# A change to a kernel

A Trainium2 kernel in Tile. Each change is traced through the code before it is run; then its result is given, and at the end why.

## The inputs

From the reference program:

~~~python
D_MODEL = 1024
BATCH = 1
SEQ = 256
DEPTH = 4
N_MIXERS = 3
MEM_LEN = 256
BLOCK = 128
ROPE_THETA = 10000.0
NEG = -1e30
LN_EPS = 1e-5
RMS_EPS = 1e-6
A_HEADS = 16
A_KV_HEADS = 4
A_HEAD_DIM = 64
A_WINDOW = 128
LRU_WIDTH = D_MODEL
LRU_BLOCKS = 4
LRU_BLOCK_W = LRU_WIDTH // LRU_BLOCKS
LRU_CONV = 4
LRU_C = 8.0
C_HEADS = 8
C_NOPE = 128
C_ROPE = 64
C_V = 128
C_Q_RANK = 384
C_KV_RANK = 256
X_HEADS = 4
X_HEAD_DIM = D_MODEL // X_HEADS
D_FF = 2816
FFN_CONV = 3
ALPHA = (2.0 * DEPTH) ** 0.25
BETA = (8.0 * DEPTH) ** -0.25
N_A = (DEPTH + 2) // 3
N_B = (DEPTH + 1) // 3
N_C = DEPTH // 3
DEPTH_2 = 1
PLE_DIM = 256
EPS = 1e-6
RET_HEADS = 4
RET_QK_DIM = 256
RET_V_DIM = 512
RET_CHUNK = 128
RET_ROPE_BASE = 10000.0
DIL_GROUPS = ((128, 1), (512, 4), (2048, 16))
DIL_SLOTS = 8
DIL_HEAD_DIM = 64
DIL_BLOCK = 128
ROPE_THETA_2 = 500000.0
ROPE_DIM = DIL_HEAD_DIM // 4
D_FF_2 = 4 * D_MODEL
RET_QK_W = RET_HEADS * RET_QK_DIM
RET_V_W = RET_HEADS * RET_V_DIM
def setup_inputs(seed=0):
    out = dict(first_inputs(seed))
    for name, value in second_inputs(seed + 1).items():
        if name != "x":
            out[name + "_2"] = value
    return out
def setup_inputs(seed=0):
    import zlib
    import numpy as np
    out = dict(_drawn_inputs(seed))
    spreads = {}
    factors = {'a_sinks': 4.031,
     'b_conv_b': 6.298,
     'b_b_rgate': 8.0,
     'b_b_igate': 8.0,
     'c_q_norm': 8.0,
     'c_kv_norm': 8.0,
     'f_conv_b': 8.0,
     'b_gate_2': 8.0,
     'g_post_mix_2': 4.082,
     'g_pre_mlp_2': 13.184,
     'g_post_mlp_2': 19.523,
     'g_pre_ple_2': 33.207,
     'b_ple_gate_2': 64.0,
     'g_post_ple_2': 25.633}
    for name, (base, spread) in spreads.items():
        noise = np.random.default_rng([zlib.crc32(name.encode()), seed]).standard_normal(out[name].shape)
        drawn = base * np.exp(spread * noise) if base else spread * noise
        out[name] = __import__('jax').numpy.asarray(drawn.astype(out[name].dtype))
    for name, factor in factors.items():
        out[name] = (out[name] * factor).astype(out[name].dtype)
    return out
~~~

## The kernel

This version passes the check below. Parts that the changes do not touch are left out, as marked.

~~~python
import math
from contextlib import ExitStack
import numpy as np
import concourse.bass as bass
import concourse.tile as tile
from concourse import mybir
from concourse.masks import make_identity
from concourse._compat import with_exitstack
F32 = mybir.dt.float32
F32R = mybir.dt.float32r
I32 = mybir.dt.int32
AF = mybir.ActivationFunctionType
ALU = mybir.AluOpType
AX = mybir.AxisListType.X
P = 128
D = 1024
T = 256
NT = 2
KD = D // P
DEPTH = 4
ALPHA = (2.0 * DEPTH) ** 0.25
LN_EPS = 1e-5
RMS_EPS = 1e-6
DFF = 2816
NFT = DFF // P
NEG = -1e30
GELU_A = 0.044715
GELU_S = math.sqrt(2.0 / math.pi)
TWO_PI = 2.0 * math.pi
def _parts(v, n, bits=12):
    out = []
    for _ in range(n):
        e = math.floor(math.log2(abs(v)))
        q = 2.0 ** (e - bits + 1)
        p = math.floor(v / q) * q
        out.append(p)
        v -= p
    return out
PI_PARTS = _parts(TWO_PI, 3)
PI_PARTS[2] = float(np.float32(TWO_PI - PI_PARTS[0] - PI_PARTS[1]))
LAG = 8
PIECE = 512
SPLIT = (2, 3)
SPLIT2 = (1, 1)
S_BUFS = {"e": 4, "q": 3, "p": 3, "pT": 4, "o": 1}
PS_BUFS = {"acc": 2, "po": 1, "tq": 1, "sc": 2, "tr": 2}
def col(n):
    return slice(n * 512, n * 512 + 512)
def tok(t):
    return slice(t * P, (t + 1) * P)
class Cols:
    def __init__(self, net, src, K, ncol):
        self.net, self.src, self.K, self.ncol = net, src, K, ncol
        self.kpu = 1024 // ncol
        self.kpr = 2 * self.kpu
        self.got, self.raws = {}, {}
    def load(self, k, pieces=1):
        net, ncol = self.net, self.ncol
        k0 = k // self.kpr * self.kpr
        if k0 not in self.raws:
            n = min(self.kpr, self.K - k0)
            r = self.raws[k0] = net.raw.tile([P, 2048], F32, tag="raw", name=net.nm("raw"))
            src = self.src(k0, n)
            dst = r[:, : n * ncol]
            if len(src.shape) == 3:
                dst, m = dst.rearrange("p (a n) -> p a n", a=n), n // pieces
                for x in range(0, n, m):
                    net.nc.sync.dma_start(dst[:, x : x + m], src[:, x : x + m])
            else:
                dst = dst.rearrange("p (a g n) -> p a g n", a=n, g=src.shape[2])
                for g in range(src.shape[2]):
                    net.nc.sync.dma_start(dst[:, :, g], src[:, :, g])
        return self.raws[k0], k0
    def get(self, k):
        if k not in self.got:
            net, ncol = self.net, self.ncol
            r, k0 = self.load(k)
# ... lines 78 to 86 left out
                    self.got[k0 + u + i] = (h[:, c], l[:, c])
        return self.got[k]
class Cat:
    def __init__(self, tiles):
        self.tiles = tiles
    def __getitem__(self, ix):
        a, k, b = ix
        return self.tiles[k // 4][a, k % 4, b]
class Skew:
    def __init__(self, depth=1):
        self.depth, self.todo = depth, []
    def unit(self, first, second):
        first()
        if len(self.todo) == self.depth:
            self.pop()
        self.todo.append([second])
    def then(self, f):
        self.todo[-1].append(f)
    def pop(self):
        for f in self.todo.pop(0):
            f()
    def flush(self):
        while self.todo:
            self.pop()
class Net:
    def __init__(self, ctx, tc, I, out, stop=None):
        self.ctx, self.tc, self.I, self.out, self.stop = ctx, tc, I, out, stop
        self.nc = tc.nc
        self.cnt = 0
        self.phase = "start"
    def nm(self, s):
        self.cnt += 1
        return f"{self.phase}.{s}_{self.cnt}"
    def pool(self, name, bufs, ctx=None, **kw):
        return (ctx or self.ctx).enter_context(self.tc.tile_pool(name=name, bufs=bufs, **kw))
    def s(self, tag, shape, dt=F32):
        return self.sp.tile([P] + list(shape), dt, tag=tag, name=self.nm(tag), bufs=S_BUFS[tag])
    def tiny(self, tag, shape):
        return self.tp.tile([P] + list(shape), F32, tag=tag, name=self.nm(tag))
    def wtile(self):
        return (self.wp.tile([P, 1024], F32R, tag="wh", name=self.nm("wh")),
                self.wp.tile([P, 1024], F32R, tag="wl", name=self.nm("wl")))
    def ps(self, tag, shape=(512,)):
        return self.pp.tile([P] + list(shape), F32, tag=tag, name=self.nm(tag), bufs=PS_BUFS[tag])
    def accs(self, t):
        return [self.ps("po"), self.ps("tq")] if t else [self.ps("acc"), self.ps("acc")]
    def vec(self, src, tag, pool=None):
        t = (pool or self.gb).tile([P, D], F32, tag=tag, name=self.nm("vec"))
        self.nc.sync.dma_start(t[:, : src.shape[0]], src.partition_broadcast(P))
        return t
    def split(self, src, hi, lo):
        self.nc.scalar.activation(hi, src, AF.Copy)
        self.nc.vector.tensor_sub(lo, src, hi.bitcast(F32))
    def cols(self, W, c0, ncol, K=KD):
        Wr = W.rearrange("(a p) n -> p a n", p=P)
        return Cols(self, lambda k0, n: Wr[:, k0 : k0 + n, c0 : c0 + ncol], K, ncol)
    def mm_nat(self, ps, Th, Tl, k, t, w, start, stop, csel=None):
        wh, wl = w
        if csel is not None:
            wh, wl = csel(wh), csel(wl)
        mm = self.nc.tensor.matmul
        mm(ps, Th[:, k, tok(t)], wh, start=start, stop=False)
        mm(ps, Th[:, k, tok(t)], wl, start=False, stop=False)
        mm(ps, Tl[:, k, tok(t)], wh, start=False, stop=stop)
    def mm_T(self, ps, w, cs, rh, rl, start, stop):
        wh, wl = w
        mm = self.nc.tensor.matmul
        mm(ps, wh[:, cs], rh, start=start, stop=False)
        mm(ps, wh[:, cs], rl, start=False, stop=False)
        mm(ps, wl[:, cs], rh, start=False, stop=stop)
    def proj_nat(self, ps, Th, Tl, t, cols, csel=None):
        for k in range(cols.K):
            self.mm_nat(ps, Th, Tl, k, t, cols.get(k), k == 0, k == cols.K - 1, csel)
    def proj_T(self, ps, cols, c0, Th, Tl):
        for k in range(cols.K):
            self.mm_T(ps, cols.get(k), slice(c0, c0 + P), Th[:, k, :], Tl[:, k, :], k == 0, k == cols.K - 1)
    def transp(self, src, n=4, tag="tr"):
        ps = self.ps(tag, (n, P))
        for j in range(n):
            self.nc.tensor.transpose(ps[:, j], src[:, j * P : (j + 1) * P], self.ident)
        return ps
    def T_split(self, src, hi, lo, n=4):
        self.split(self.transp(src, n), hi, lo)
    def rsqrt(self, v, n, eps):
        r = self.tiny("rs0", [1])
        self.nc.vector.tensor_scalar(r, v, 1.0 / n, eps, ALU.mult, ALU.add)
        o = self.tiny("rs1", [1])
        self.nc.gpsimd.tensor_tensor(o, r, self.mhalf, ALU.pow)
        return o
    def to_xT(self, t, n, src):
        sl = (slice(None), slice(4 * n, 4 * n + 4), tok(t))
        self.T_split(src, self.xTh[sl], self.xTl[sl])
    def new_xT(self):
        self.xTh = self.xp.tile([P, KD, T], F32R, tag="xTh", name=self.nm("xTh"))
        self.xTl = self.xp.tile([P, KD, T], F32R, tag="xTl", name=self.nm("xTl"))
    def new_oT(self):
        return (self.op.tile([P, KD, T], F32R, tag="oTh", name=self.nm("oTh")),
                self.op.tile([P, KD, T], F32R, tag="oTl", name=self.nm("oTl")))
    def ln(self, t, ps, g, b, xT=True):
        nc = self.nc
        x = self.x[t]
# ... lines 188 to 200 left out
    def steps(self, K, lag, split):
        def kn(t):
            m = K - split[t]
            return [(t, k, n) for k in range(m) for n in range(2)] + [(t, k, n) for n in range(2) for k in range(m, K)]
        a, b = kn(0), kn(1)
        out, i = a[: 2 * lag], 0
        for i in range(2 * K):
            out += a[2 * lag + i : 2 * lag + i + 1] + b[i : i + 1]
        return out
    def out_proj(self, cols, Th, Tl, tail, lag=LAG, split=SPLIT):
        K = cols.K
        acc, left = {}, [2 * K, 2 * K]
        for t, k, n in self.steps(K, min(lag, K), split):
            if t not in acc:
                acc[t] = self.accs(t)
            self.mm_nat(acc[t][n], Th, Tl, k, t, cols.get(k), k == 0, k == K - 1, lambda a: a[:, col(n)])
            left[t] -= 1
            if not left[t]:
                tail(t, acc[t])
    def ln_tail(self, i, j, xT=True):
        g = self.vec(self.I["ln_g"][i, j], "g")
        b = self.vec(self.I["ln_b"][i, j], "b")
        made = []
        def tail(t, ps):
            if not made and xT:
                self.new_xT()
                made.append(1)
            self.ln(t, ps, g, b, xT)
        return tail
    def setup(self):
        nc, I = self.nc, self.I
        self.const = self.pool("const", 1)
        self.raw = self.pool("raw", 3)
        self.wp = self.pool("w", 8)
        self.xp = self.pool("x", 1)
        self.gb = self.pool("gb", 1)
# ... lines 237 to 239 left out
        self.ident = self.const.tile([P, P], F32, name="ident")
        make_identity(nc, self.ident)
        self.mhalf = self.const.tile([P, 1], F32, name="mhalf")
        nc.vector.memset(self.mhalf, -0.5)
        self.x = [self.xp.tile([P, D], F32, tag=f"x{t}", name=f"x{t}") for t in range(NT)]
# ... lines 245 to 249 left out
        self.first.load(4)
        self.new_xT()
        self.x_xT(0)
    def x_xT(self, t):
        for n in range(2):
            self.to_xT(t, n, self.x[t][:, col(n)])
    def memkv(self, mp):
        nc, I = self.nc, self.I
        mT = [Cat([mp.tile([P, 4, T], F32R, tag=t, name=self.nm("memT")) for t in tags])
              for tags in (("kT", "mT1"), ("mT2", "mT3"))]
        for t in range(NT):
            for n in range(2):
                m = self.s("e", [512])
                nc.sync.dma_start(m, I["mem"][0, tok(t), col(n)])
                sl = (slice(None), slice(0, 4), tok(t))
                self.split(self.transp(m, 4, "tq"), mT[0].tiles[n][sl], mT[1].tiles[n][sl])
        self.memk = self.memp.tile([P, KD, T], F32, name="memk")
        self.memv = self.memp.tile([P, 2, D], F32, name="memv")
        W = I["mem_w_kv"]
        for p in range(4):
            w = self.cols(W, p * 256, 256)
            for j in range(2):
                ps = self.ps("acc", (T,))
                self.proj_T(ps, w, j * P, *mT)
                nc.scalar.activation(self.memk[:, 2 * p + j], ps, AF.Copy)
        for n in range(2):
            w = self.cols(W, D + n * 512, 512)
            for t in range(NT):
                ps = self.ps("acc")
                self.proj_nat(ps, *mT, t, w)
                nc.scalar.activation(self.memv[:, t, col(n)], ps, AF.Copy)
    def cross(self, i):
        nc, I = self.nc, self.I
        oTh, oTl = self.new_oT()
        ws = [self.cols(I["x_w_q"][i], n * 512, 512) for n in range(2)]
        sc = 256.0 ** -0.5
        def query(t, n):
            ps = self.ps("acc")
            self.proj_nat(ps, self.xTh, self.xTl, t, ws[n])
            q = self.s("e", [512])
            nc.scalar.activation(q, ps, AF.Copy)
            pt = self.transp(q, 4, "tq")
            qT = self.s("q", [4, P])
            nc.vector.tensor_copy(qT, pt)
            return qT
        def attn(t, n, qT):
            p = self.s("p", [2, T])
            def scores():
                pss = self.ps("sc", (2, T))
                for h in range(2):
                    for k in range(2):
                        nc.tensor.matmul(pss[:, h], qT[:, 2 * h + k], self.memk[:, 4 * n + 2 * h + k],
                                         start=k == 0, stop=k == 1)
                nm = self.tiny("nm", [2])
                nc.vector.tensor_reduce(nm, pss, AX, ALU.max)
                nc.vector.tensor_scalar_mul(nm, nm, -sc)
                sm = self.tiny("den", [2])
                for h in range(2):
                    nc.scalar.activation(p[:, h], pss[:, h], AF.Exp, bias=nm[:, h : h + 1], scale=sc,
                                         accum_out=sm[:, h : h + 1])
                rs = self.tiny("rd", [2])
                nc.vector.reciprocal(rs, sm)
                for h in range(2):
                    nc.vector.tensor_scalar_mul(p[:, h], p[:, h], rs[:, h : h + 1])
            def values():
                pT = self.s("pT", [2, 2, P])
                pt = self.transp(p.rearrange("p a n -> p (a n)"))
                nc.scalar.activation(pT.rearrange("p a b n -> p (a b) n"), pt, AF.Copy)
                po = self.ps("po", (4, P))
                for h in range(2):
                    for dt in range(2):
                        for m in range(2):
                            c = (2 * n + h) * 256 + dt * P
                            nc.tensor.matmul(po[:, 2 * h + dt], self.memv[:, m, c : c + P], pT[:, h, m],
                                             start=m == 0, stop=m == 1)
                sl = (slice(None), slice(4 * n, 4 * n + 4), tok(t))
                self.split(po, oTh[sl], oTl[sl])
            return scores, values
        sk = Skew()
        todo = [(t, n) for t in range(NT) for n in range(2)]
        qs = [query(*todo[0])]
        for x, tn in enumerate(todo):
            if x + 1 < len(todo):
                qs.append(query(*todo[x + 1]))
            sk.unit(*attn(*tn, qs[x]))
        sk.flush()
        self.phase += "o"
        self.out_proj(self.cols(I["x_w_o"][i], 0, D), oTh, oTl, self.ln_tail(i, 1))
    def ffn_cols(self, i):
        nc, I = self.nc, self.I
        rows = self.s("p", [4, P])
        for k in range(3):
            nc.sync.dma_start(rows[:44, k], I["f_conv_w"][i, k].rearrange("(f p) -> f p", p=P))
        nc.sync.dma_start(rows[:44, 3], I["f_conv_b"][i].rearrange("(f p) -> f p", p=P))
        ps = self.ps("tr", (4, 44))
        for k in range(4):
            nc.tensor.transpose(ps[:, k], rows[:44, k], self.ident[:44, :44])
        c = self.rp.tile([P, 4, 44], F32, tag="cols", name=self.nm("cols"))
        nc.vector.tensor_copy(c, ps)
        return c
    def nat_chunk(self, ws, t, dst, func=AF.Copy):
        out = []
        for w in ws:
            ps = self.ps("acc")
            self.proj_nat(ps, self.xTh, self.xTl, t, w)
            a = dst[:, len(out)]
            self.nc.scalar.activation(a, ps, func)
            out.append(a)
        return out
    def ffn(self, i, cc, pool):
        nc, I = self.nc, self.I
        W = I["f_w_up"][i]
        NPR = NFT // 2
        acc = {}
        def conv(ps, b, p):
            hc = self.s("e", [2, T])
            for j in range(2):
                f = b * NFT + 2 * p + j
                nc.scalar.activation(hc[:, j], ps[j], AF.Identity, bias=cc[:, 3, f : f + 1], scale=cc[:, 2, f : f + 1])
                for s in (1, 2):
                    nc.vector.scalar_tensor_tensor(hc[:, j, s:], ps[j][:, : T - s], cc[:, 2 - s, f : f + 1],
                                                   hc[:, j, s:], ALU.mult, ALU.add)
            return hc
        def glu(g, u):
            th = self.s("p", [2, T])
            nc.scalar.activation(th, g, AF.Tanh, scale=0.5)
            nc.vector.scalar_tensor_tensor(g, th, 1.0, g, ALU.add, ALU.mult)
            nc.vector.scalar_tensor_tensor(u, g, 0.5, u, ALU.mult, ALU.mult)
            hi, lo = self.s("q", [2, T], F32R), self.s("pT", [2, T], F32R)
            self.split(u, hi, lo)
            return hi, lo
        def up(p):
            gu = []
            for b in range(2):
                w = self.cols(W, b * DFF + p * 256, 256)
                pss = []
                for j in range(2):
                    ps = self.ps(("sc", "tr")[j], (T,))
                    self.proj_T(ps, w, j * P, self.xTh, self.xTl)
                    pss.append(ps)
                gu.append(conv(pss, b, p))
            return glu(*gu)
        def nat_up(nat, p):
            gu = []
            for b in range(2):
                ps = self.ps(("sc", "tr")[b], (2, T))
                for t in range(NT):
                    for j in range(2):
                        c = (2 * p + j) * P
                        nc.tensor.transpose(ps[:, j, tok(t)], nat[t][b][:, c : c + P], self.ident)
                gu.append(conv([ps[:, 0], ps[:, 1]], b, p))
            return glu(*gu)
        def down(p, w, hl, t):
            if p == 0:
                acc[t] = self.accs(t)
            for j in range(2):
                k = 2 * p + j
                for n in range(2):
                    self.mm_nat(acc[t][n], *hl, j, t, w.get(j), k == 0, k == NFT - 1, lambda a, n=n: a[:, col(n)])
        def wdown(p):
            return self.cols(I["f_w_down"][i, p * 256 : (p + 1) * 256], 0, D, 2)
        LAST = 3 if i < DEPTH - 1 else 4
        hl = {}
        def flush(p):
            if p < NPR - LAST:
                w = wdown(p)
                for t in range(NT):
                    down(p, w, hl[p], t)
        with self.tc.tile_pool(name=f"nat{i}", bufs=1) as np_:
            ws = [self.cols(W, b * DFF, 512) for b in range(2)]
            nat = [self.nat_chunk(ws, t, np_.tile([P, 2, 512], F32, name=self.nm("nat"))) for t in range(NT)]
# ... lines 421 to 428 left out
            def tail(t, ps):
                lnt(t, ps)
                if t == 0:
                    self.new_xT()
                self.pre_norm(t, g)
        flush(0)
        flush(2)
        for p in range(4, NPR):
            hl[p] = up(p)
            flush(1 if p == 4 else p - 2)
        flush(NPR - 2)
        flush(NPR - 1)
        self.down_end(acc, [wdown(p) for p in range(NPR - LAST, NPR)], [hl[p] for p in range(NPR - LAST, NPR)], tail)
    def down_end(self, acc, ws, hl, tail, split=SPLIT2):
        n_k = 2 * len(ws)
        left = [2 * n_k, 2 * n_k]
        for t, k, n in self.steps(n_k, n_k, split):
            self.mm_nat(acc[t][n], *hl[k // 2], k % 2, t, ws[k // 2].get(k % 2), False, k == n_k - 1,
                        lambda a: a[:, col(n)])
            left[t] -= 1
            if not left[t]:
                tail(t, acc[t])
    def rope(self, x, H, t, outs=None):
        nc = self.nc
        a, b = self.s("e", [H, 64]), self.s("e", [H, 64])
        C = self.ropeC[:, t, None, :].to_broadcast([P, H, 64])
# ... lines 455 to 464 left out
    def swa(self, j, mp):
        nc, I = self.nc, self.I
        W = I["a_w_qkv"][j]
        oTh, oTl = self.new_oT()
        sinks = mp.tile([P, 16], F32, tag="sinks", name=self.nm("sinks"))
        nc.sync.dma_start(sinks, I["a_sinks"][j].partition_broadcast(P))
        kT = mp.tile([P, 4, T], F32, tag="kT", name=self.nm("kT"))
        v = mp.tile([P, 2, 256], F32, tag="v", name=self.nm("v"))
        wkv = self.cols(W, 1024, 512) if j else self.first
        wq = [self.cols(W, n * 512, 512) for n in range(2)]
        def kv(t):
            ps = self.ps("acc")
            self.proj_nat(ps, self.xTh, self.xTl, t, wkv)
            nc.scalar.activation(v[:, t], ps[:, 256:512], AF.Copy)
            kd = self.s("q", [4, 2, 64])
            self.rope(ps[:, 0:256].rearrange("p (h d) -> p h d", d=64), 4, t, [kd[:, :, 0], kd[:, :, 1]])
            pt = self.transp(kd.rearrange("p a b d -> p (a b d)"), 4, "tq")
            nc.scalar.activation(kT[:, :, tok(t)], pt, AF.Copy)
        def q(t, c):
            ps = self.ps("acc")
            self.proj_nat(ps, self.xTh, self.xTl, t, wq[c])
            r = self.rope(ps.rearrange("p (h d) -> p h d", d=64), 8, t)
            qT = self.s("q", [4, P])
            nc.scalar.activation(qT, self.transp(r.rearrange("p h d -> p (h d)"), 4, "tq"), AF.Copy)
            return qT
        sk = Skew()
        def attn(t, c, qT):
            nk = (t + 1) * P
            nh = 512 // nk
            nkt = t + 1
            mask = self.mask[:, 256 - nk : 256]
            den = self.tiny("den", [4, 2])
            nm = self.tiny("nm", [4, 2])
            snk = sinks[:, 8 * c : 8 * c + 8].rearrange("p (a b) -> p a b", b=2)
            po = []
            def group(i0, par):
                r0 = 64 * par
                sm = self.s("p", [nh, nk])
                def scores():
                    ps = self.ps("sc", (nh, nk))
                    for x in range(nh):
                        g = (8 * c + 2 * (i0 + x)) // 4
                        nc.tensor.matmul(ps[:, x], qT[r0 : r0 + 64, i0 + x, :], kT[r0 : r0 + 64, g, :nk],
                                         start=True, stop=True)
                    nc.vector.scalar_tensor_tensor(sm, ps, 0.125, mask[:, None, :].to_broadcast([P, nh, nk]),
                                                   ALU.mult, ALU.add)
                    mx = self.tiny("mx", [nh])
                    nc.vector.tensor_reduce(mx, sm, AX, ALU.max)
                    nmx = nm[:, i0 : i0 + nh, par]
                    nc.vector.tensor_tensor(mx, mx, snk[:, i0 : i0 + nh, par], ALU.max)
                    nc.vector.tensor_scalar_mul(nmx, mx, -1.0)
                    for x in range(nh):
                        nc.scalar.activation(sm[:, x], sm[:, x], AF.Exp, bias=nm[:, i0 + x, par : par + 1],
                                             accum_out=den[:, i0 + x, par : par + 1])
                def values():
                    if not po:
                        po.append(self.ps("po", (8, 64)))
                    pT = self.s("pT", [nh, nkt, P])
                    pt = self.transp(sm.rearrange("p a n -> p (a n)"))
                    nc.scalar.activation(pT.rearrange("p a b n -> p (a b) n"), pt, AF.Copy)
                    for x in range(nh):
                        h = 2 * (i0 + x) + par
                        g = (8 * c + h) // 4
                        for kt in range(nkt):
                            nc.tensor.matmul(po[0][:, h], pT[:, x, kt], v[:, kt, g * 64 : g * 64 + 64],
                                             start=kt == 0, stop=kt == nkt - 1)
                return scores, values
            def finish():
                es = self.tiny("es", [4, 2])
                nc.vector.tensor_add(es, nm, snk)
                nc.scalar.activation(es, es, AF.Exp)
                nc.vector.tensor_add(den, den, es)
                rd = self.tiny("rd", [8])
                nc.vector.reciprocal(rd, den.rearrange("p a b -> p (a b)"))
                o = self.s("o", [8, 64])
                nc.vector.tensor_mul(o, po[0], rd[:, :, None].to_broadcast([P, 8, 64]))
                sl = (slice(None), slice(4 * c, 4 * c + 4), tok(t))
                self.T_split(o.rearrange("p h d -> p (h d)"), oTh[sl], oTl[sl])
            for i0 in range(0, 4, nh):
                for par in range(2):
                    sk.unit(*group(i0, par))
            sk.then(finish)
        kv(0)
        if j:
            q00 = q(0, 0)
            kv(1)
        else:
            self.x_xT(1)
            kv(1)
            q00 = q(0, 0)
        attn(0, 0, q00)
        q01 = q(0, 1)
        attn(0, 1, q01)
        q10 = q(1, 0)
        attn(1, 0, q10)
        q11 = q(1, 1)
        attn(1, 1, q11)
        sk.flush()
        return oTh, oTl
    def lru(self, j, mp):
        nc, I = self.nc, self.I
        rows = self.s("p", [P])
        vecs = [I["b_conv_w"][j, k] for k in range(4)] + [I[n][j] for n in ("b_conv_b", "b_b_rgate", "b_b_igate", "b_lambda")]
        for n, v in enumerate(vecs):
            nc.sync.dma_start(rows[8 * n : 8 * n + 8], v.rearrange("(f p) -> f p", p=P))
        psr = self.ps("tr", (64,))
        nc.tensor.transpose(psr, rows[:64], self.ident[:64, :64])
        cc = mp.tile([P, 8, 8], F32, name=self.nm("cc"))
        nc.vector.tensor_copy(cc.rearrange("p a b -> p (a b)"), psr)
        half = mp.tile([P, 2, 8], F32, name=self.nm("half"))
        nc.vector.tensor_scalar_mul(half, cc[:, 5:7], 0.5)
        lam = cc[:, 7]
        c4, e = mp.tile([P, 8], F32, name=self.nm("c4")), self.tiny("es", [8])
# ... lines 578 to 585 left out
        u = mp.tile([P, 8, T], F32, name=self.nm("u"))
        uh, ul = self.new_oT()
        W = I["b_w_in"][j]
        ws = [self.cols(W, D + n * 512, 512) for n in range(2)]
        nat = [self.nat_chunk(ws, t, mp.tile([P, 2, 512], F32, tag="am"[t], name=self.nm("nat"))) for t in range(NT)]
# ... lines 591 to 603 left out
        def gate_w(name):
            Wg = I[name][j].rearrange("h (a p) n -> p (h a) n", p=P)
            return Cols(self, lambda k0, n: Wg[:, k0 : k0 + n], 8, 256)
        wr, wi = gate_w("b_w_rgate"), gate_w("b_w_igate")
        am = {}
        def gates(hb):
            if hb % 2 == 0:
                am[hb // 2] = [mp.tile([P, 4, T], F32, tag=n, name=self.nm(n)) for n in "am"]
# ... lines 612 to 630 left out
        def scan(x):
            a, m = am[x]
            m2 = m.rearrange("p a n -> p (a n)")
            nc.scalar.activation(m2, m2, AF.Sqrt, scale=-1.0)
            for y in range(2):
                uf = u[:, 4 * x + 2 * y : 4 * x + 2 * y + 2]
                mf = m[:, 2 * y : 2 * y + 2]
                nc.vector.scalar_tensor_tensor(mf, uf, 0.5, mf, ALU.mult, ALU.mult)
                for z in range(2):
                    nc.vector.tensor_tensor_scan(uf[:, z], a[:, 2 * y + z], mf[:, z], 0.0, ALU.mult, ALU.add)
        def gelu(p):
            w = self.cols(W, p * 256, 256)
            ps = self.ps(("acc", "po", "acc", "tq")[p], (2, T))
            for q in range(2):
                self.proj_T(ps[:, q], w, q * P, self.xTh, self.xTl)
            g = self.s("e", [2, T])
            nc.scalar.activation(g, ps, AF.Square)
            nc.vector.scalar_tensor_tensor(g, g, 1.0 / GELU_A, ps, ALU.add, ALU.mult)
            nc.scalar.activation(g, g, AF.Tanh, scale=GELU_S * GELU_A)
            nc.vector.scalar_tensor_tensor(g, g, 1.0, ps, ALU.add, ALU.mult)
            return g
# ... lines 652 to 666 left out
    def mla(self, j, mp):
        nc, I = self.nc, self.I
# ... lines 669 to 671 left out
        cq = mp.tile([P, 2, 3, T], F32R, name=self.nm("cq"))
        ckv = mp.tile([P, 2, 2, T], F32R, name=self.nm("ckv"))
        krT = mp.tile([P, T], F32, name=self.nm("krT"))
# ... lines 675 to 689 left out
        v = self.xp.tile([P, 2, D], F32, tag="xTh", name=self.nm("v"))
# ... lines 691 to 693 left out
        def shared(hf):
            wq = self.cols(Wq, hf * 768, 768, 3)
            wkv = self.cols(Wkv, hf * 1024, 1024, 2)
            qrT = mp.tile([P, 2, 2, P], F32, tag="qrT", name=self.nm("qrT"), bufs=1)
# ... lines 698 to 708 left out
        def head(hl, wq, wkv):
            ps = self.ps("acc", (2, T))
            self.proj_T(ps[:, 0], wq, hl * 192, cq[:, 0], cq[:, 1])
            self.proj_T(ps[:, 1], wkv, hl * 256, ckv[:, 0], ckv[:, 1])
            qk = self.s("q", [2, T])
            nc.scalar.activation(qk, ps, AF.Copy)
            return qk
        def attn(h, qk, qrT):
            hl = h % 4
            r0 = 64 * (hl % 2)
            p = self.s("p", [384])
            def scores():
                pss = self.ps("sc", (384,))
                for t in range(NT):
                    o = pss[:, t * P : t * P + (t + 1) * P]
                    nk = (t + 1) * P
                    nc.tensor.matmul(o, qk[:, 0, tok(t)], qk[:, 1, :nk], start=True, stop=False)
                    nc.tensor.matmul(o, qrT[r0 : r0 + 64, t, hl // 2], krT[r0 : r0 + 64, :nk], start=False, stop=True)
                nc.vector.scalar_tensor_tensor(p, pss, sc, self.mask[:, 128:512], ALU.mult, ALU.add)
                nm, den, rd = (self.tiny(x, [2]) for x in ("nm", "den", "rd"))
                cs = [slice(t * P, t * P + (t + 1) * P) for t in range(NT)]
                for t in range(NT):
                    nc.vector.tensor_reduce(nm[:, t : t + 1], p[:, cs[t]], AX, ALU.max)
                nc.vector.tensor_scalar_mul(nm, nm, -1.0)
                for t in range(NT):
                    nc.scalar.activation(p[:, cs[t]], p[:, cs[t]], AF.Exp, bias=nm[:, t : t + 1],
                                         accum_out=den[:, t : t + 1])
                nc.vector.reciprocal(rd, den)
                for t in range(NT):
                    nc.vector.tensor_scalar_mul(p[:, cs[t]], p[:, cs[t]], rd[:, t : t + 1])
            def values():
                pT = self.s("pT", [3, P])
                nc.scalar.activation(pT, self.transp(p, 3), AF.Copy)
                pT2 = pT.rearrange("p a n -> p (a n)")
                po = self.ps("po", (T,))
                nc.tensor.matmul(po, v[:, 0, h * P : (h + 1) * P], pT2[:, 0:256], start=True, stop=False)
                nc.tensor.matmul(po[:, P:], v[:, 1, h * P : (h + 1) * P], pT2[:, 256:384], start=False, stop=True)
                self.split(po, oTh[:, h], oTl[:, h])
            return scores, values
        sk = Skew()
        ready = []
        for hf in range(2):
            wq, wkv, qrT = shared(hf)
            for hl in range(4):
                ready.append((4 * hf + hl, head(hl, wq, wkv), qrT))
                if len(ready) > 1:
                    sk.unit(*attn(*ready.pop(0)))
        sk.unit(*attn(*ready.pop(0)))
        sk.flush()
        return oTh, oTl
    def block1(self):
        I = self.I
        n = 0
        with ExitStack() as c2:
# ... lines 763 to 766 left out
            self.ropeC = cp.tile([P, 2, 64], F32, name="ropeC")
            self.ropeS = cp.tile([P, 2, 64], F32, name="ropeS")
            self.mask = cp.tile([P, 512], F32, name="mask")
            for t, nme in ((self.ropeC, "rope_c"), (self.ropeS, "rope_s"), (self.mask, "mask")):
                self.nc.sync.dma_start(t, I[nme])
            for i in range(DEPTH):
                kind, j = i % 3, i // 3
                self.phase = f"b{i}" + ("swa", "lru", "mla")[kind]
                with self.tc.tile_pool(name=f"m{i}", bufs=1) as mp:
                    oT = (self.swa, self.lru, self.mla)[kind](j, mp)
                    if i == 0:
                        self.phase = "memkv"
                        self.memkv(mp)
                self.phase = f"b{i}mo"
                W = I[("a_w_o", "b_w_o", "c_w_o")[kind]][j]
                self.out_proj(self.cols(W, 0, D), *oT, self.ln_tail(i, 0))
                n += 1
                if n == self.stop:
                    return True
                self.phase = f"b{i}x"
                cc = self.ffn_cols(i)
                self.cross(i)
                n += 1
                if n == self.stop:
                    return True
                if i == DEPTH - 1:
                    self.phase = "ang"
                    self.cp = self.pool("c2", 1, side="right")
                    self.angles()
                self.phase = f"b{i}f"
                with self.tc.tile_pool(name=f"pre{i}", bufs=1) as pool:
                    self.ffn(i, cc, pool)
                n += 1
                if n == self.stop:
                    return True
    def row_rsqrt(self, parts, n):
        ss = self.tiny("ss", [2])
        for i, a in enumerate(parts):
            junk = self.s("p", [512])
            self.nc.scalar.activation(junk, a, AF.Square, accum_out=ss[:, i : i + 1])
        v, o = self.tiny("rs0", [2]), self.tiny("rs1", [1])
        self.nc.vector.tensor_scalar(v[:, 0:1], ss[:, 0:1], 1.0 / n, RMS_EPS, ALU.mult, ALU.add)
        self.nc.vector.scalar_tensor_tensor(v[:, 1:2], ss[:, 1:2], 1.0 / n, v[:, 0:1], ALU.mult, ALU.add)
        self.nc.gpsimd.tensor_tensor(o, v[:, 1:2], self.mhalf, ALU.pow)
        return o
    def pre_norm(self, t, g):
        x = self.x[t]
        r = self.row_rsqrt([x[:, col(0)], x[:, col(1)]], D)
        for n in range(2):
            u = self.s("pT", [512])
            self.nc.vector.scalar_tensor_tensor(u, x[:, col(n)], r, g[:, col(n)], ALU.mult, ALU.mult)
            self.to_xT(t, n, u)
    def post_norm(self, t, ps, g):
        x = self.x[t]
        us = [self.s("pT", [512]) for _ in range(2)]
        r = self.row_rsqrt(ps, D)
        for n in range(2):
            self.nc.vector.tensor_mul(us[n], ps[n], g[:, col(n)])
        for n in range(2):
            self.nc.vector.scalar_tensor_tensor(x[:, col(n)], us[n], r, x[:, col(n)], ALU.mult, ALU.add)
    def norms_tail(self, post, pre):
        gp = self.vec(self.I[post][0], "g")
        gn = self.vec(self.I[pre][0], "b")
        made = []
        def tail(t, ps):
            if not made:
                self.new_xT()
                made.append(1)
            self.post_norm(t, ps, gp)
            self.pre_norm(t, gn)
        return tail
    def angles(self):
        nc, I = self.nc, self.I
        NA = T + 16
        pb = self.s("e", [T], I32)
        nc.sync.dma_start(pb, I["positions_2"][0].partition_broadcast(P))
        pc = self.cp.tile([P, 2], I32, name="posc")
        for t in range(NT):
            nc.sync.dma_start(pc[:, t : t + 1], I["positions_2"][0, tok(t)].unsqueeze(1))
        fr = self.cp.tile([P, 9], F32, name="freqs")
# ... lines 847 to 857 left out
        def nearest(o, a, m):
            nc.vector.tensor_scalar(o, a, 1.0 / TWO_PI, m, ALU.mult, ALU.add)
            nc.vector.tensor_scalar_add(o, o, -m)
        def less(k, part, a):
            nc.vector.scalar_tensor_tensor(r, k, -part, a, ALU.mult, ALU.add)
# ... lines 863 to 873 left out
        self.sin = self.cp.tile([P, NA], F32, name="sin")
        self.cos = self.cp.tile([P, NA], F32, name="cos")
        nc.scalar.activation(self.sin, r, AF.Sin)
        nc.scalar.activation(self.cos, ab, AF.Sin, bias=hp, scale=-1.0)
        self.dC = self.cp.tile([P, 2, 2, 8], F32, name="dC")
        self.dS = self.cp.tile([P, 2, 2, 8], F32, name="dS")
# ... lines 880 to 884 left out
    def b2(self, tag, shape):
        return self.bp.tile([P] + list(shape), F32, tag=tag, name=self.nm(tag))
    def o4(self, tag="o"):
        b = {"o": 2, "ya": 1}[tag]
        return (self.op.tile([P, 4, T], F32R, tag=tag + "h", name=self.nm(tag + "h"), bufs=b),
                self.op.tile([P, 4, T], F32R, tag=tag + "l", name=self.nm(tag + "l"), bufs=b))
    def dil_proj(self, sp):
        nc = self.nc
        W = self.I["w_in_2"][0]
        def cols(c0):
            Wr = W[:, c0 : c0 + 1536].rearrange("(a p) (g s n) -> p a g s n", p=P, g=3, s=4)
            return Cols(self, lambda k0, n: Wr[:, k0 : k0 + n, :, sp, :], KD, 384)
        kT, qT, v = self.b2("B", [3, T]), self.b2("C", [3, T]), self.b2("A", [2, 384])
# ... lines 898 to 914 left out
        for t in range(NT):
            ps = self.ps("acc", (384,))
            self.proj_nat(ps, self.xTh, self.xTl, t, wv)
            nc.scalar.activation(v[:, t], ps, AF.Copy)
        return qT, kT, v
    def dil_attn(self, sp, qkv, yh, yl, sk):
        nc = self.nc
        qT, kT, v = qkv
        def tile(t):
            nkt = t + 1
            nk = nkt * P
            parts = ((0, 1, 2),) if t == 0 else ((0, 1), (2,))
            den = self.tiny("den", [2, 2])
            po = []
            def slot(h):
                r0 = 64 * h
                sms = []
                def scores():
                    mxs = self.tiny("mx", [2])
                    for i, gs in enumerate(parts):
                        ps = self.ps("sc", (len(gs), nk))
                        for x, g in enumerate(gs):
                            nc.tensor.matmul(ps[:, x], qT[r0 : r0 + 64, g, tok(t)], kT[r0 : r0 + 64, g, :nk],
                                             start=True, stop=True)
                        sm = self.s("p", [len(gs), nk])
                        nc.vector.scalar_tensor_tensor(sm, ps, 0.125, self.dmask[:, gs[0] : gs[-1] + 1, T - nk :],
                                                       ALU.mult, ALU.add)
                        sms.append(sm.rearrange("p g n -> p (g n)"))
                        nc.vector.tensor_reduce(mxs[:, i : i + 1], sms[i], AX, ALU.max)
                    nm = self.tiny("nm", [1])
                    if t:
                        nc.vector.tensor_tensor(mxs[:, 0:1], mxs[:, 0:1], mxs[:, 1:2], ALU.max)
                    nc.vector.tensor_scalar_mul(nm, mxs[:, 0:1], -1.0)
                    for i in range(len(parts)):
                        nc.scalar.activation(sms[i], sms[i], AF.Exp, bias=nm, accum_out=den[:, h, i : i + 1])
                def values():
                    if not po:
                        po.append(self.ps("po", (2, 64)))
                    m = 0
                    for i, gs in enumerate(parts):
                        n = len(gs) * nkt
                        pT = self.s("pT", [n, P])
                        nc.scalar.activation(pT, self.transp(sms[i], n), AF.Copy)
                        for x in range(n):
                            g, kt = gs[x // nkt], x % nkt
                            nc.tensor.matmul(po[0][:, h], pT[:, x], v[:, kt, g * P + r0 : g * P + r0 + 64],
                                             start=m == 0, stop=m == 3 * nkt - 1)
                            m += 1
                return scores, values
            def finish():
                rd = self.tiny("rd", [2])
                if t:
                    nc.vector.tensor_add(den[:, :, 0], den[:, :, 0], den[:, :, 1])
                nc.vector.reciprocal(rd, den[:, :, 0])
                o = self.s("o", [2, 64])
                nc.vector.tensor_mul(o, po[0], rd[:, :, None].to_broadcast([P, 2, 64]))
                pt = self.transp(o.rearrange("p h d -> p (h d)"), 1)
                self.split(pt[:, 0], yh[:, sp, tok(t)], yl[:, sp, tok(t)])
            for h in range(2):
                sk.unit(*slot(h))
            sk.then(finish)
        for t in range(NT):
            tile(t)
    def gate_proj(self, c0, b, tag, ptag):
        nc = self.nc
        sg = [self.b2(tag, [D]) for _ in range(NT)]
        for n in range(2):
            w = self.cols(self.I["w_in_2"][0], c0 + n * 512, 512)
            bb = self.s("o", [512])
            nc.sync.dma_start(bb, b[col(n)].partition_broadcast(P))
            for t in range(NT):
                ps = self.ps(ptag)
                self.proj_nat(ps, self.xTh, self.xTl, t, w)
                o = sg[t][:, col(n)]
                nc.vector.tensor_add(o, ps, bb)
                nc.scalar.activation(o, o, AF.Tanh, scale=0.5)
        return sg
    def ret_proj(self, h):
        nc = self.nc
        W = self.I["w_in_2"][0]
        out = []
        for c0, tag in ((0, "C"), (1024, "D")):
# ... lines 997 to 1001 left out
            C = self.cos[:, None, :T].to_broadcast([P, 2, T])
            S = self.sin[:, :T]
# ... lines 1004 to 1023 left out
    def ret_attn(self, h, q, k, v, sg):
# ... lines 1025 to 1030 left out
        for x in range(2):
            nc.tensor.matmul(ps[:, 256:384], k[:, x, P:T], q[:, x, P:T], start=x == 0, stop=x == 1)
        st = self.s("pT", [384])
        nc.vector.tensor_mul(st, ps, dec)
        yh, yl = self.o4()
# ... lines 1036 to 1050 left out
        nc, I = self.nc, self.I
        ya = self.o4("ya")
        sk = Skew()
# ... lines 1054 to 1060 left out
        def ret_out(h, y, w, t):
            if h == 0:
                acc[t] = self.accs(t)
            for k in range(4):
                for n in range(2):
                    self.mm_nat(acc[t][n], *y, k, t, w.get(k), h == 0 and k == 0, h == 3 and k == 3,
                                lambda a, n=n: a[:, col(n)])
        self.phase = "rp0"
# ... lines 1069 to 1081 left out
        self.phase = "gr"
        sgr = self.gate_proj(10752, I["b_gate_2"][0, 0], "A", "sc")
        self.phase = "ro3"
# ... lines 1085 to 1089 left out
        self.phase = "ga"
        sga = self.gate_proj(11776, I["b_gate_2"][0, 1], "B", "sc")
        mT = [self.o4(), self.o4()]
        def mixed(t, ps):
            for n in range(2):
                g = sga[t][:, col(n)]
                nc.vector.scalar_tensor_tensor(g, g, 1.0, ps[n], ALU.add, ALU.mult)
                nc.vector.tensor_add(g, g, sgr[t][:, col(n)])
                pt = self.transp(g)
                hi, lo = mT[n][0][:, :, tok(t)], mT[n][1][:, :, tok(t)]
                nc.scalar.activation(hi, pt, AF.Copy, scale=0.5)
                nc.vector.scalar_tensor_tensor(lo, pt, 0.5, hi.bitcast(F32), ALU.mult, ALU.subtract)
        self.phase = "do"
        self.out_proj(self.cols(I["w_dil_out_2"][0], 0, D, 4), *ya, mixed)
        self.phase = "wo"
# ... lines 1105 to 1107 left out
        nc, I = self.nc, self.I
        pT = self.s("q", [2, T], F32R), self.s("pT", [2, T], F32R)
# ... lines 1110 to 1121 left out
    def mlp(self):
        nc, I = self.nc, self.I
        W = I["w_up_2"][0]
        acc = {}
        NPR = 16
        def up(p):
            w = self.cols(W, p * 256, 256)
            ps = self.ps(("sc", "tr")[p % 2], (2, T))
            for j in range(2):
                self.proj_T(ps[:, j], w, j * P, self.xTh, self.xTl)
            r, r2 = self.s("e", [2, T]), self.s("p", [2, T])
            nc.vector.tensor_scalar_max(r, ps, 0.0)
            nc.vector.tensor_mul(r2, r, r)
            hi, lo = self.s("q", [2, T], F32R), self.s("pT", [2, T], F32R)
            self.split(r2, hi, lo)
            return hi, lo
        def nat_up(nat, p):
            ps = self.ps(("sc", "tr")[p % 2], (2, T))
            for t in range(NT):
                for j in range(2):
                    c = (2 * (p % 2) + j) * P
                    nc.tensor.transpose(ps[:, j, tok(t)], nat[t][p // 2][:, c : c + P], self.ident)
            r2 = self.s("p", [2, T])
            nc.scalar.activation(r2, ps, AF.Square)
            hi, lo = self.s("q", [2, T], F32R), self.s("pT", [2, T], F32R)
            self.split(r2, hi, lo)
            return hi, lo
        def down(p, w, hl, t):
            if p == 0:
                acc[t] = self.accs(t)
            for j in range(2):
                for n in range(2):
                    self.mm_nat(acc[t][n], *hl, j, t, w.get(j), p == 0 and j == 0, p == NPR - 1 and j == 1,
                                lambda a, n=n: a[:, col(n)])
        def wdown(p):
            return self.cols(I["w_down_2"][0, p * 256 : (p + 1) * 256], 0, D, 2)
        LAST = 4
        hl = {}
        def flush(p):
            if p < NPR - LAST:
                w = wdown(p)
                for t in range(NT):
                    down(p, w, hl[p], t)
# ... lines 1165 to 1182 left out
        nc, I = self.nc, self.I
        ws = [self.cols(I["w_ple_gate_2"][0], n * 512, 512) for n in range(2)]
        gp = self.vec(I["g_post_ple_2"][0], "g")
        bb = self.vec(I["b_ple_gate_2"][0], "b")
# ... lines 1187 to 1207 left out
    def block2(self):
        with ExitStack() as c2:
            self.bp = self.pool("b", 2, c2)
            self.op = self.pool("o2", 1, c2)
            self.dmask = self.cp.tile([P, 3, T], F32, name="dmask")
# ... lines 1213 to 1222 left out
    def finish(self):
        for t in range(NT):
            self.nc.sync.dma_start(self.out[0, tok(t), :], self.x[t])
@with_exitstack
def kernel_body(ctx: ExitStack, tc: tile.TileContext, I, out, stop=None):
    net = Net(ctx, tc, I, out, stop)
    net.setup()
    if net.block1():
        net.finish()
    else:
        net.block2()
def _consts():
# ... lines 1235 to 1237 left out
    def nat(a):
        return np.ascontiguousarray(a.reshape(2, P, -1).transpose(1, 0, 2)).astype(np.float32)
# ... lines 1240 to 1253 left out
    return {
        "dil_mask": np.stack(dil, 1).astype(f32),
        "decay": dec.astype(f32),
        "freqs": np.concatenate([rinv[:, None], np.tile(dfr[None, :], (P, 1))], 1).astype(f32),
# ... lines 1258 to 1261 left out
_INS = [
# ... lines 1263 to 1269 left out
def kernel(**inputs):
# ... lines 1271 to 1276 left out
    for name, a in given.items():
        arrays[f"in_{name}_dram"] = a
        args[name] = nc.dram_tensor(f"in_{name}_dram", a.shape, mybir.dt.from_np(a.dtype), kind="ExternalInput").ap()
    out = nc.dram_tensor("out_0_dram", (1, T, D), F32, kind="ExternalOutput").ap()
# ... lines 1281 to 1285 left out
~~~

## The check

Each version is built for the chip and then run in the instruction-level simulator with its race detector on. The run must end, and the outputs must be finite and agree with the reference within bounds. A version can fail by a data race, a semaphore race, a deadlock, NaN or inf, wrong values, a read of memory that it has not written, or a refusal by the build. The simulator fills memory that was never written with NaN and refuses most reads of bytes that still belong to an earlier tile. Tile gives a tile its slot at its first write; tiles of one tag take their slots in the order in which the code first writes them, while other ready work may be reordered; a deadlock over slots is found when the kernel is built.

## Change 1, to the kernel above

~~~diff
--- before.py
+++ after.py
@@ -42,7 +42,7 @@
 PIECE = 512
 SPLIT = (2, 3)
 SPLIT2 = (1, 1)
-S_BUFS = {"e": 4, "q": 3, "p": 3, "pT": 4, "o": 1}
+S_BUFS = {"e": 4, "q": 3, "p": 3, "pT": 4}
 PS_BUFS = {"acc": 2, "po": 1, "tq": 1, "sc": 2, "tr": 2}
 def col(n):
     return slice(n * 512, n * 512 + 512)
@@ -93,18 +93,22 @@
         a, k, b = ix
         return self.tiles[k // 4][a, k % 4, b]
 class Skew:
-    def __init__(self, depth=1):
-        self.depth, self.todo = depth, []
+    def __init__(self, fill=()):
+        self.todo, self.fill = [], iter(fill)
     def unit(self, first, second):
         first()
-        if len(self.todo) == self.depth:
-            self.pop()
+        next(self.fill, None)
+        self.flush()
         self.todo.append([second])
     def then(self, f):
         self.todo[-1].append(f)
     def pop(self):
         for f in self.todo.pop(0):
             f()
+    def rest(self):
+        self.flush()
+        for _ in self.fill:
+            pass
     def flush(self):
         while self.todo:
             self.pop()
@@ -256,13 +260,14 @@
     def memkv(self, mp):
         nc, I = self.nc, self.I
         mT = [Cat([mp.tile([P, 4, T], F32R, tag=t, name=self.nm("memT")) for t in tags])
-              for tags in (("kT", "mT1"), ("mT2", "mT3"))]
+              for tags in (("mT0", "mT1"), ("mT2", "mT3"))]
         for t in range(NT):
             for n in range(2):
                 m = self.s("e", [512])
                 nc.sync.dma_start(m, I["mem"][0, tok(t), col(n)])
                 sl = (slice(None), slice(0, 4), tok(t))
                 self.split(self.transp(m, 4, "tq"), mT[0].tiles[n][sl], mT[1].tiles[n][sl])
+            yield
         self.memk = self.memp.tile([P, KD, T], F32, name="memk")
         self.memv = self.memp.tile([P, 2, D], F32, name="memv")
         W = I["mem_w_kv"]
@@ -272,12 +277,14 @@
                 ps = self.ps("acc", (T,))
                 self.proj_T(ps, w, j * P, *mT)
                 nc.scalar.activation(self.memk[:, 2 * p + j], ps, AF.Copy)
+            yield
         for n in range(2):
             w = self.cols(W, D + n * 512, 512)
             for t in range(NT):
                 ps = self.ps("acc")
                 self.proj_nat(ps, *mT, t, w)
                 nc.scalar.activation(self.memv[:, t, col(n)], ps, AF.Copy)
+                yield
     def cross(self, i):
         nc, I = self.nc, self.I
         oTh, oTl = self.new_oT()
@@ -487,7 +494,7 @@
             qT = self.s("q", [4, P])
             nc.scalar.activation(qT, self.transp(r.rearrange("p h d -> p (h d)"), 4, "tq"), AF.Copy)
             return qT
-        sk = Skew()
+        sk = Skew(() if j else self.memkv(mp))
         def attn(t, c, qT):
             nk = (t + 1) * P
             nh = 512 // nk
@@ -536,7 +543,7 @@
                 nc.vector.tensor_add(den, den, es)
                 rd = self.tiny("rd", [8])
                 nc.vector.reciprocal(rd, den.rearrange("p a b -> p (a b)"))
-                o = self.s("o", [8, 64])
+                o = self.s("q", [8, 64])
                 nc.vector.tensor_mul(o, po[0], rd[:, :, None].to_broadcast([P, 8, 64]))
                 sl = (slice(None), slice(4 * c, 4 * c + 4), tok(t))
                 self.T_split(o.rearrange("p h d -> p (h d)"), oTh[sl], oTl[sl])
@@ -559,7 +566,7 @@
         attn(1, 0, q10)
         q11 = q(1, 1)
         attn(1, 1, q11)
-        sk.flush()
+        sk.rest()
         return oTh, oTl
     def lru(self, j, mp):
         nc, I = self.nc, self.I
@@ -774,9 +781,6 @@
                 self.phase = f"b{i}" + ("swa", "lru", "mla")[kind]
                 with self.tc.tile_pool(name=f"m{i}", bufs=1) as mp:
                     oT = (self.swa, self.lru, self.mla)[kind](j, mp)
-                    if i == 0:
-                        self.phase = "memkv"
-                        self.memkv(mp)
                 self.phase = f"b{i}mo"
                 W = I[("a_w_o", "b_w_o", "c_w_o")[kind]][j]
                 self.out_proj(self.cols(W, 0, D), *oT, self.ln_tail(i, 0))
@@ -966,7 +970,7 @@
                 if t:
                     nc.vector.tensor_add(den[:, :, 0], den[:, :, 0], den[:, :, 1])
                 nc.vector.reciprocal(rd, den[:, :, 0])
-                o = self.s("o", [2, 64])
+                o = self.s("q", [2, 64])
                 nc.vector.tensor_mul(o, po[0], rd[:, :, None].to_broadcast([P, 2, 64]))
                 pt = self.transp(o.rearrange("p h d -> p (h d)"), 1)
                 self.split(pt[:, 0], yh[:, sp, tok(t)], yl[:, sp, tok(t)])
@@ -980,7 +984,7 @@
         sg = [self.b2(tag, [D]) for _ in range(NT)]
         for n in range(2):
             w = self.cols(self.I["w_in_2"][0], c0 + n * 512, 512)
-            bb = self.s("o", [512])
+            bb = self.s("e", [512])
             nc.sync.dma_start(bb, b[col(n)].partition_broadcast(P))
             for t in range(NT):
                 ps = self.ps(ptag)
~~~

### Trace

1. Hunks in order.
- `S_BUFS` loses "o": one 2048-byte slot per partition leaves pool `sp`.
- `Skew`: the depth argument goes; a `fill` iterator is advanced once per unit, between `first()` and `flush()`; `rest()` is added.
- `memkv`: first tile's tag "kT" becomes "mT0" (a new 4 KiB tag in `mp`); the function becomes a generator with yields after each memory token tile, each `p`, and each `(n, t)`.
- `swa`: `Skew(() if j else self.memkv(mp))`; `o` moves from tag "o" to "q"; `sk.flush()` becomes `sk.rest()`.
- `block1`: the direct call to `memkv` goes.
- `dil_attn`: `o` moves to "q". `gate_proj`: `bb` moves to "e".

2. Skew itself. Formerly depth 1: run `first`, pop the one pending entry, append. Now `flush` empties a list that never holds more than one entry. `Skew()` gives `iter(())`, and `next(self.fill, None)` returns None. All printed callers pass no depth, so cross, mla and the dilated attention trace the same order. Closed by `self.todo.append([second])` after `self.flush()`.

3. How many fills run? `memkv` yields 2 + 4 + 4 = 10 times. Units of layer 0: for t=0, `nh = 512 // 128 = 4`, so `i0` takes only 0, giving 2 units each for (0,0) and (0,1). For t=1, `nh = 2`, so 4 units each for (1,0) and (1,1). In all 12 units. All ten pieces and the generator's end are reached before `rest()`, and `self.memk`, `self.memv` exist before `cross(0)`.

4. Are names and readers sound? The generator body first runs in unit 1 of (0,0), inside the `with` of `m0`, so `mp` is open. `mT` tags no longer reuse kT's slot, which is needed because kT stays live through q(1,1)'s scores. Closed by `("mT0", "mT1")`.

5. Tag "q", 3 slots, in layer 0, in code order: kd of kv(0) #1, kd of kv(1) #2, q00 #3, q01 #4, o of (0,0) #5, q10 #6, o of (0,1) #7, q11 #8, o of (1,0) #9, o of (1,1) #10. Number 5 takes #2's slot, whose transposes came in kv(1). Number 6 takes q00's slot; both q00 score groups precede it. Number 7 takes q01's slot, and both of its score groups precede. Number 9 takes q10's slot, finished before q11. Every holder's last read comes earlier in the code. No cycle on "q" here.

6. PSUM tags. `memkv` uses "tq" through `self.transp(m, 4, "tq")` and "acc" through `self.ps("acc", (T,))`. Tag "po" is held from the first `values` to `finish`, and `memkv` does not touch it. Every "acc" tile in `memkv` is read by an activation right after its matmuls. Within the PSUM tags alone, no holder waits on something later.

7. Space in `m0`, per partition, printed tiles: raw 24576, w 2·8·4096 = 65536, x (x0, x1, xTh, xTl) 24576, gb 8192, s now 14·2048 = 28672, ident and mhalf about 544, oTh/oTl 16384 if single-buffered, memk/memv 16384, ropes and mask 3072, cols 704, mp 64 + 4096 + 2048 + 16384 = 22592. The sum is 211232 against about 208 KiB usable, as the Trainium skill's SBUF page gives for trn2. The tiny pool must fit in about 1,600 bytes; its depth is set in left-out lines of `setup`. The net growth is 4096 − 2048 = 2048. Tight, and not decidable from the printed lines, but not shown to overflow.

8. Weight slots. `self.wp = self.pool("w", 8)`, so tags "wh" and "wl" hold 8 tiles each. A tile is `[P, 1024]`; for ncol 512, `kpu = 1024 // 512 = 2`, so K=8 takes 4 pairs, kept in `got` for later reads. (The conversion lines of `get` are partly left out; `self.got[k0 + u + i] = (h[:, c], l[:, c])` shows the caching.)
Code order in layer 0:
- kv(0): `self.first` takes pairs #1-4; kv(1) reads them last.
- q00: `wq[0]` takes #5-8.
- attn(0,0): two units, fills 1 and 2, memory transposes only, no weights.
- q01: `wq[1]` takes #9-12, in the slots of #1-4, released after kv(1).
All 8 pairs are now held by `wq[0]` and `wq[1]`.

9. When do those pairs become free? `wq[0]` is read again by `q10 = q(1, 0)`, and `wq[1]` by `q11 = q(1, 1)`, through `cols.get(k)` on the cached tiles. Both come after attn(0,1).

10. What does attn(0,1) now ask for? In its first unit `next(self.fill, None)` is the third advance: it allocates memk and memv, then p=0: `w = self.cols(W, p * 256, 256)`, `ps = self.ps("acc", (T,))`, `self.proj_T(ps, w, j * P, *mT)`. For ncol 256, `kpu = 4`, so K=8 takes pairs #13 and #14. Pair #13 has no free slot until q10's matmuls for k=0 and 1 have read `wq[0]`'s first pair.

11. Could the scheduler run q10's matmuls ahead, since other ready work may be reordered? q10 begins with `ps = self.ps("acc")`. The "acc" tiles in code order are q01's, then memkv p=0 j=0 and j=1, p=1 j=0 and j=1 (second unit), then q10's. Tiles of one tag are first written in code order, so q10's first matmul cannot write its "acc" tile before memkv's p=0 tile has its first write. That first write is `mm(ps, wh[:, cs], rh, start=start, stop=False)` with `wh` from #13.

12. The circle: #13 waits for release of a `wq[0]` pair; that waits for q10's matmuls; q10's "acc" waits behind memkv's "acc" tile; that tile's first matmul needs #13. `wq[1]` is no way out: its last reader q11 uses an "acc" tile later still. A second "acc" slot does not help, because the order of first writes is what binds.

13. Did the earlier version have this? There `memkv` ran after `sk.flush()`, when q10 and q11 already preceded it, so `wq[0]` and `wq[1]` were free to go. The moved call is what places a ninth pair between the two uses of the cached eight.

14. Remaining places. In `dil_attn`, `o` on "q" is consumed by its transpose at once; "q" use in left-out mixer lines is unseen. In `gate_proj`, `bb` on "e" is read by two adds per `n`, with 4 slots and no other "e" in the printed lines there. Nothing further is shown to fail.

15. Weighing. The weight-slot circle holds on every schedule that keeps each tag's order, and a build finds slot deadlocks. The space sum in step 7 is the only rival and would also surface at build, but it rests on unseen sizes. Forecast: the build stops on a deadlock over "wh"/"wl" slots and "acc" order in layer 0.

Verdict before the run: it deadlocks (chance of passing: 6 in 100).

### Result

The version deadlocked.

~~~text
DeadlockException: Deadlock detected!
Tile b0swa.wh_92_495 (needed by I-497, InstActivation from kernel.py::142) is waiting for a slot of tag 'wh' of pool 'w' (bufs=8); all of that tag's slots are held by b0swa.wh_34_260, b0swa.wh_36_266, b0swa.wh_39_286, b0swa.wh_41_292, b0swa.wh_72_410, b0swa.wh_74_416, b0swa.wh_77_436, b0swa.wh_79_442.
Tile b0swa.raw_143_832 (needed by I-833, InstDMACopy from kernel.py::68) is waiting for a slot of tag 'raw' of pool 'raw' (bufs=3); all of that tag's slots are held by b0swa.raw_107_600, b0swa.raw_127_729, b0swa.raw_91_493.
Tile b0xo.vec_337_1846 (needed by I-1847, InstDMACopy from kernel.py::139) is waiting for a slot of tag 'g' of pool 'gb' (bufs=1); all of that tag's slots are held by b0mo.vec_224_1284.
Tile b0xo.vec_338_1848 (needed by I-1849, InstDMACopy from kernel.py::139) is waiting for a slot of tag 'b' of pool 'gb' (bufs=1); all of that tag's slots are held by b0mo.vec_225_1286.
If the tiles on a line above must be live at the same time, raise bufs= for their tag or give some of them another tag.
  line 1285, in kernel: with tile.TileContext(nc) as tc:
~~~

## Trying a fix

Steps 8 to 12 found this: `b0swa.wh_92_495` is step 10's pair #13, and the eight holders, `wh_34_260` to `wh_79_442`, are `wq[0]` and `wq[1]`. The repair must delay weight pieces until `q10`; yielding per memory half tile does so.

~~~diff
--- before.py
+++ after.py
@@ -268,5 +268,5 @@
                 sl = (slice(None), slice(0, 4), tok(t))
                 self.split(self.transp(m, 4, "tq"), mT[0].tiles[n][sl], mT[1].tiles[n][sl])
-            yield
+                yield
         self.memk = self.memp.tile([P, KD, T], F32, name="memk")
         self.memv = self.memp.tile([P, 2, D], F32, name="memv")
~~~

Now 4 + 4 + 4 = 12 yields meet 12 units. The four units of t=0 take only memory transposes; `p = 0` starts in the first unit of `attn(1, 0)`, after `q10` has read `wq[0]` last, and `q11` frees `wq[1]` before the value pieces. `rest()` ends the generator. No tile is added. Left over are the "q" slots in left-out mixer lines, which the first deadlock may have hidden. Chance of passing: 85 in 100.

The patched version passed the check.

The pass confirms that holding the weight pieces back until `q10` removes the deadlock; the patched version was not run on a chip. It cures the fault by moving one `yield`, and with it the order of the work. All of the change stays, but every weight piece comes two units later, so that none stands in `attn(0, 1)`, whose two units get memory transposes. The "must" above is too strong: the circle of step 12 needs both the held slots and the "acc" order, so the delay is one repair and not the only one that could break it.

## Why change 1 failed

The deciding rule is that tiles of one tag are first written in code order, which the check's text states. A spare "acc" slot or a reordering of ready work therefore cannot let q10 pass `memkv`. The message names the wait on "wh" and its eight holders; the "acc" link is not in it and follows from this rule.

On a chip. The build stops while the instructions are being ordered, so no program exists and nothing reaches a chip.

The trace in hindsight. Steps 8 to 12 decided it, and they hold. Recounted for the failing version: 10 yields, 12 units, 14 slots of 2048 bytes, and 211232 bytes in step 7.

Step 7 left the tiny pool's size open because it rests on left-out lines. The patched version keeps "mT0" and the smaller `S_BUFS`, so the space fits there. Step 14's doubt about "q" in unseen mixer lines is likewise settled for that version by its pass. Step 8 leaned on partly left-out lines of `get`; the eight holders in the message bear it out.

To carry over. When a job that loads weights is moved in between two uses of cached weight tiles, count the cached tiles still to be read, together with those the job holds at once, against the tag's slots. If they do not fit, check whether the remaining readers wait behind the moved job, through a tag's first-write order as here, or through a slot or data.
